# A change to a kernel

A Trainium2 kernel in raw Bass. Each change is traced through the code before it is run; then its result is given, and at the end why.

## The inputs

From the reference program:

~~~python
D_MODEL = 1024
BATCH = 1
SEQ = 256
DEPTH = 2
CHUNK = 64
Q_BLOCK = 128
HEAD_DIM = 64
FOX_HEADS = D_MODEL // (2 * HEAD_DIM)
FOX_WIDTH = FOX_HEADS * HEAD_DIM
DIFF_HEADS = D_MODEL // (4 * HEAD_DIM)
DIFF_V_DIM = 2 * HEAD_DIM
DIFF_QK_WIDTH = DIFF_HEADS * 2 * HEAD_DIM
DIFF_OUT = DIFF_HEADS * DIFF_V_DIM
SWA_Q_HEADS = D_MODEL // (2 * HEAD_DIM)
SWA_KV_HEADS = 2
SWA_GROUP = SWA_Q_HEADS // SWA_KV_HEADS
SWA_WINDOW = 128
SWA_CHUNKS = SWA_WINDOW // CHUNK
SWA_Q_WIDTH = SWA_Q_HEADS * HEAD_DIM
SWA_KV_WIDTH = SWA_KV_HEADS * HEAD_DIM
CHK_HEADS = D_MODEL // (2 * HEAD_DIM)
CHK_WIDTH = CHK_HEADS * HEAD_DIM
CHK_LEFT = 8
CHK_BAND = (CHK_LEFT + 1) * CHUNK
CHK_REL_CLIP = 256
EVEN_WIDTHS = (FOX_WIDTH, FOX_WIDTH, FOX_WIDTH, FOX_HEADS, DIFF_QK_WIDTH, DIFF_QK_WIDTH, DIFF_OUT)
EVEN_IN = 3 * FOX_WIDTH + FOX_HEADS + 2 * DIFF_QK_WIDTH + DIFF_OUT
EVEN_OUT = FOX_WIDTH + DIFF_OUT
ODD_IN = SWA_Q_WIDTH + 2 * SWA_KV_WIDTH + 3 * CHK_WIDTH
T5_BUCKETS = 32
def setup_inputs(seed: int = 0) -> dict:
    key = jax.random.key(seed)
    ks = jax.random.split(key, 24)
    n_even = (DEPTH + 1) // 2
    n_odd = DEPTH // 2
    f32 = jnp.float32
    def nrm(k, shape, sc):
        return jax.random.normal(k, shape, f32) * sc
    inv = D_MODEL ** -0.5
    return {
        'x': nrm(ks[0], (BATCH, SEQ, D_MODEL), 1.0),
        'c': nrm(ks[1], (BATCH, D_MODEL), 1.0),
        't5_bias': nrm(ks[2], (T5_BUCKETS, T5_HEADS), 0.5),
        'norm_mix': 1.0 + nrm(ks[3], (DEPTH, D_MODEL), 0.05),
        'norm_ffn': 1.0 + nrm(ks[4], (DEPTH, D_MODEL), 0.05),
        'w_mod': nrm(ks[5], (DEPTH, D_MODEL, 6 * D_MODEL), 0.5 * inv),
        'b_mod': nrm(ks[6], (DEPTH, 6 * D_MODEL), 0.02),
        'even_w_in': nrm(ks[7], (n_even, D_MODEL, EVEN_IN), inv),
        'even_w_out': nrm(ks[8], (n_even, EVEN_OUT, D_MODEL), EVEN_OUT ** -0.5),
        'fox_f_bias': 3.0 + nrm(ks[9], (n_even, FOX_HEADS), 0.5),
        'diff_lambda': nrm(ks[10], (n_even, 4, HEAD_DIM), 0.1),
        'diff_subln': 1.0 + nrm(ks[11], (n_even, DIFF_V_DIM), 0.05),
        'odd_w_in': nrm(ks[12], (n_odd, D_MODEL, ODD_IN), inv),
        'odd_w_out': nrm(ks[13], (n_odd, ODD_OUT, D_MODEL), ODD_OUT ** -0.5),
        'swa_sinks': nrm(ks[14], (n_odd, SWA_Q_HEADS), 0.5),
        'chunk_rel_bias': nrm(ks[15], (n_odd, 2 * CHK_REL_CLIP + 1, CHK_HEADS), 0.5),
        'peer_w_q': nrm(ks[16], (DEPTH, D_MODEL, PEER_HEADS * PEER_DQ), inv),
        'peer_sub_keys': nrm(ks[17], (DEPTH, PEER_HEADS, 2, PEER_NKEYS, PEER_DQ // 2), (PEER_DQ // 2) ** -0.5),
        'peer_u': nrm(ks[18], (DEPTH, PEER_EXPERTS, D_MODEL), inv),
        'peer_v': nrm(ks[19], (DEPTH, PEER_EXPERTS, D_MODEL), 0.25),
        'final_norm': 1.0 + nrm(ks[20], (D_MODEL,), 0.05),
    }
def setup_inputs(seed=0):
    import zlib
    import numpy as np
    out = dict(_drawn_inputs(seed))
    spreads = {}
    factors = {'norm_mix': 4.233,
     'norm_ffn': 4.187,
     'diff_lambda': 3.19,
     'diff_subln': 5.349,
     'swa_sinks': 64.0,
     'chunk_rel_bias': 3.287}
    for name, (base, spread) in spreads.items():
        noise = np.random.default_rng([zlib.crc32(name.encode()), seed]).standard_normal(out[name].shape)
        drawn = base * np.exp(spread * noise) if base else spread * noise
        out[name] = __import__('jax').numpy.asarray(drawn.astype(out[name].dtype))
    for name, factor in factors.items():
        out[name] = (out[name] * factor).astype(out[name].dtype)
    return out
~~~

## The kernel

This version passes the check below. Parts that the changes do not touch are left out, as marked.

~~~python
import math
from contextlib import ExitStack
import numpy as np
import concourse.bass as bass
from concourse import mybir
ALU = mybir.AluOpType
ACT = mybir.ActivationFunctionType
F32 = mybir.dt.float32
F32R = mybir.dt.float32r
BF16 = mybir.dt.bfloat16
U32 = mybir.dt.uint32
AX_X = mybir.AxisListType.X
P = 128
D = 1024
KT = D // P
T = 256
TT = T // P
LAYERS = 2
HD = 64
CHUNK = 64
MAPS = 16
MAPW = 3 * P
PH = 8
TOPK = 16
NKEY = 128
NMOD = 6 * KT
# ... lines 27 to 30 left out
SPLITS = 2
# ... lines 32 to 36 left out
STREAM = 2 * NKEY
GROUPS = P // 4
# ... lines 39 to 47 stand in the diff
QUERY_STEPS = (38, 20)
MIXED_MODS = 16
MIX_STEP = 3
WQ_RING = 4
WIDE = 4
NCAND = WIDE * TOPK + (TOPK - WIDE) * 4
HALF = D // 2
QK_TILES = (16, 13)
V_WIDTHS = ((512, 512), (512, 128))
Q_TILES = (tuple(range(0, 4)) + tuple(range(8, 12)), tuple(range(0, 4)) + tuple(range(5, 9)))
GATE_COLS = 8
# ... lines 59 to 62 left out
C_ROW = 3 * P
# ... lines 64 to 67 left out
V_AT = QK_AT + 16 * T
BIAS_AT = (V_AT + TT * D, win_cols(1))
S_AT = 0
PT_AT = MAPS * MAPW
WOUT_AT = PT_AT + 4 * MAPW
WQ_AT = WOUT_AT + KT * D
# ... lines 74 to 76 left out
BIG = P * T
WIN_TILES = win_cols(1) // D
# ... lines 79 to 81 left out
Q_VAL, Q_IDX, Q_TOP, Q_POS, Q_REP, Q_CAND, Q_REP2 = 0, 512, 1024, 1280, 1536, 2048, 2560
Q_TMP, Q_IDF, Q_A, Q_B, Q_AF, Q_BF, Q_E, Q_G = 3072, 5120, 5632, 5888, 6144, 6400, 7168, 7424
# ... lines 84 to 119 left out
def value_products(l):
    out = []
    if l == 0:
        out += [(i, i * HD, HD, i // 2, (i % 2) * HD) for i in range(8)]
        out += [(8 + 2 * h, 512 + h * 2 * HD, 2 * HD, 4 + h, 0) for h in range(4)]
    else:
# ... lines 126 to 131 stand in the diff
            return ctx.enter_context(nc.sbuf_tensor(name, shape, dt))
        def sem(name):
            return ctx.enter_context(nc.semaphore(name))
        big = sb("big", [P, BIG])
# ... lines 136 to 141 left out
        hi = sb("hi", [P, SPLITS, D], F32R)
        lo = sb("lo", [P, SPLITS, D], F32R)
# ... lines 144 to 148 left out
        c_all = sb("c_all", [P, D])
        work = sb("work", [P, 4, T])
        stat = sb("stat", [P, 256])
# ... lines 152 to 158 stand in the diff
        first_mods += [big[:, QK_AT + n * D:QK_AT + (n + 1) * D] for n in range(4)]
        first_mods += [raw[:, 2 + n] for n in range(2)]
        first_mods += [big[:, n * D:(n + 1) * D] for n in range(LATE_MODS)]
# ... lines 162 to 164 left out
        bank = [ctx.enter_context(nc.psum_tensor(f"bank{i}", [P, 512], F32)) for i in range(8)]
# ... lines 166 to 168 left out
        row = cst[:, C_ROW:C_ROW + 1]
# ... lines 170 to 183 left out
        ident_bf = par[:, 560:624].bitcast(BF16)
# ... lines 185 to 189 left out
        gsum = stat[:, 160:176]
        grec = stat[:, 176:192]
# ... lines 192 to 197 left out
        pT = big[:, PT_AT:PT_AT + 4 * MAPW].rearrange("p (m n) -> p m n", m=4)
        qk = big[:, QK_AT:QK_AT + 16 * T].rearrange("p (m n) -> p m n", m=16)
        vv = big[:, V_AT:V_AT + TT * D].rearrange("p (m n) -> p m n", m=TT)
# ... lines 201 to 206 left out
        g_store = [nc.dram_tensor(f"g_store{l}", (NKEY * P * SCATTERED, 1), F32, kind="Internal").ap() for l in range(LAYERS)]
        gates = big[:].rearrange("p (j t) -> p j t", j=NKEY)
# ... lines 209 to 220 left out
        def w_v(l, part, k):
            at = QK_TILES[l] * D + (V_WIDTHS[l][0] * KT if part else 0) + k * V_WIDTHS[l][part]
            return big[:, at:at + V_WIDTHS[l][part]]
        def w_gate(k):
            at = QK_TILES[0] * D + sum(V_WIDTHS[0]) * KT + k * GATE_COLS
            return big[:, at:at + GATE_COLS]
        def q_area(at, size, **kw):
            names = list(kw)
            v = big[:, at:at + size]
            return v.rearrange("p (" + " ".join(names) + ") -> p " + " ".join(names), **{k: kw[k] for k in names[:-1]}) if names else v
        q_val = q_area(Q_VAL, 512, t=TT, h=PH, s=2, k=TOPK)
# ... lines 232 to 247 stand in the diff
        x_in = sem("x_in")
# ... lines 249 to 253 left out
        wout_in = sem("wout_in")
# ... lines 255 to 272 left out
        names = ("mod_tile", "qk_act", "qk_dve",
                 "map_ps", "map_max", "neg_ready", "exp_done", "prob_ready", "pt_ps", "pt_copied", "av_ps", "av_copied",
                 "x_mixed",
                 "q_ps", "q_copied",
# ... lines 277 to 283 stand in the diff
            s[0][n] = sem(n)
        for n in ("ph_done", "pl_done", "wh_done", "wl_done", "wt_used"):
# ... lines 286 to 288 left out
        zeroed = sem("zeroed")
# ... lines 290 to 299 left out
        def _(sp):
# ... lines 301 to 310 left out
                    sp.wait_ge(s[0]["mod_tile"], mod_before(n) + 1)
                sp.dma_start(first_mods[mod_slot(n)], a["w_mod"][0, n]).then_inc(wm_in[mod_sem(n)], 16)
            def load_mod1(n, r):
                sp.dma_start(wmod_ring[:, r], a["w_mod"][1, n]).then_inc(wm_in[r], 16)
            for l in range(LAYERS):
# ... lines 316 to 331 left out
                    sp.wait_ge(s[0]["mod_tile"], NMOD)
# ... lines 333 to 349 left out
                for n in range(4, GROUP_AT):
# ... lines 351 to 355 left out
                    if l == 0 and late == 0 and 1 <= m <= MIXED_MODS - MODS:
                        sp.wait_ge(s[1]["mod_tile"], m)
                        load_mod1(m + MODS - 1, (m + MODS - 1) % MODS)
                with sp.Fori(GROUP_AT // 4, NKEY // 4) as i:
                    for r in range(4):
# ... lines 361 to 369 stand in the diff
                for n in range(NKEY, NKEY + 8):
                    sp.wait_ge(s[l]["lo_done"], 2 * n - 6)
                    load_v(n - NKEY, n % 4)
                    if n < NKEY + 6:
# ... lines 374 to 402 stand in the diff
                    clear(1)
# ... lines 404 to 406 left out
            sp.wait_ge(out_done, 16 * KT // 2)
# ... lines 408 to 429 stand in the diff
                q4 = [(4 * D * n, min(4 * D * (n + 1), QK_TILES[l] * D)) for n in range(4)]
                at = QK_TILES[l] * D
                v0, v1 = at + KT * V_WIDTHS[l][0], at + KT * sum(V_WIDTHS[l])
# ... lines 433 to 436 left out
                if l == 0:
                    for n, (b, e) in spans:
                        if n == 0:
                            pool.wait_ge(s[0]["mod_tile"], OPEN_AT)
                            pool.dma_start(big[:, 0:2 * D], w[:, 0:2 * D]).then_inc(win_in[6], 16)
                            pool.wait_ge(s[0]["mod_tile"], EARLY - 1)
                            b = 2 * D
                        if n == 1:
                            pool.wait_ge(s[0]["mod_tile"], EARLY)
                        pool.dma_start(big[:, b:e], w[:, b:e]).then_inc(win_in[n], 16)
                    pool.dma_start(big[:, BIAS_AT[0]:BIAS_AT[0] + nb], a["bias0"]).then_inc(bias_in, 16)
                else:
                    for n, (b, e) in spans:
                        for c in range(b, e, PIECE):
                            pool.wait_ge(s[0]["a_ready"], (c + PIECE) // T)
                            pool.dma_start(big[:, c:c + PIECE], w[:, c:c + PIECE]).then_inc(win_in[n], 16)
                    for c in range(0, nb, PIECE):
                        at = BIAS_AT[1] + c
                        pool.wait_ge(s[0]["a_ready"], (at + PIECE) // T)
# ... lines 456 to 464 stand in the diff
                        pool.dma_start(big[:, KEYS_AT:KEYS_AT + 2 * D], a["keys"][l]).then_inc(keys_in, 16)
                    if h >= WQ_RING:
                        u = 2 * (h - WQ_RING) + 1
                        if 2 <= u < 2 + QUERY_SPLIT[l]:
                            pool.wait_ge(s[l]["o_used"], out_count(l, query_half(u, 1)))
                        else:
                            pool.wait_ge(s[l]["q_ps"], query_tiles(l, u))
                    at = WQ_AT + (h % WQ_RING) * 2 * D
                    pool.dma_start(big[:, at:at + 2 * D], a["w_q"][l, :, h * 2 * D:(h + 1) * 2 * D]).then_inc(wq_in[h % WQ_RING], 16)
                scatter(l)
        @block.tensor
        def _(pe):
            def mm(o, w, x, start=True, stop=True, free=False):
                return nc.tensor.matmul(o, w, x, start=start, stop=stop, skip_group_check=free)
# ... lines 479 to 491 left out
            def project_split():
# ... lines 493 to 525 left out
                for w in range(QK_TILES[1], WIN_TILES):
                    part = 0 if w < WIN_TILES - 1 else 1
                    n = V_WIDTHS[1][part]
                    for h in range(2):
# ... lines 530 to 539 left out
                        pair = 2 * (w - QK_TILES[1]) + h
# ... lines 541 to 545 left out
            def project(l):
                for u in range(QK_UNITS[l]):
# ... lines 548 to 566 left out
                    else:
                        part, t = n // TT, n % TT
# ... lines 569 to 582 left out
            def map_scores(l, i):
                tq, tk, at, _ = attention_maps(l)[i]
# ... lines 585 to 591 left out
            def turn(l, n):
                i = value_products(l)[n][0]
                pe.wait_ge(s[l]["prob_ready"], i // 4 + 1)
                if n >= 2:
                    pe.wait_ge(s[l]["pt_copied"], n - 1)
# ... lines 597 to 612 stand in the diff
                pe.wait_ge(s[l]["qk_dve"], v_n)
                if l == 0:
# ... lines 615 to 626 stand in the diff
                    pe.wait_ge(s[l]["oh_done"], out_count(l, q))
                    pe.wait_ge(s[l]["ol_done"], out_count(l, q))
# ... lines 629 to 666 left out
            def queries(l):
# ... lines 668 to 677 left out
                for h in range(PH):
                    pe.wait_ge(wq_in[h % WQ_RING], 16 * (PH // WQ_RING * l + h // WQ_RING + 1))
                    for side in range(2):
# ... lines 681 to 683 left out
                        if 2 <= u < 2 + QUERY_SPLIT[l]:
                            pe.wait_ge(s[l]["xh_done"], 2 * (l + 1))
                            pe.wait_ge(s[l]["xl_done"], 2 * (l + 1))
                            for half in range(2):
# ... lines 688 to 695 left out
                                last.then_inc(s[l]["o_used"], 1)
                            continue
                        for k in range(KT):
                            if u == 0:
                                pe.wait_ge(norms["h_ready"], KT * (2 * l + 1) + k + 1)
                            last = mm(bank[u % 4][:, 0:T], wq[:, h % WQ_RING, side, k, :], hT[:, k, :], k == 0, k == KT - 1)
                        last.then_inc(s[l]["q_ps"], 1)
# ... lines 703 to 722 stand in the diff
                    if wait:
                        pe.wait_ge(s[l]["s_sum"], n - 3 + WIDE_TILES * l)
# ... lines 725 to 753 left out
                def down(j, r, first=False, end=False):
                    pe.wait_ge(s[l]["ah_done"], j + 1)
                    pe.wait_ge(s[l]["al_done"], j + 1)
                    for h in range(2):
# ... lines 758 to 760 left out
                        for t in range(TT):
# ... lines 762 to 764 left out
                            last = mm(o, a_lo[:, r, tok], hi[:, r, c], False, end, True)
                        last.then_inc(s[l]["w_used"], 1)
                pe.wait_ge(s[l]["xh_done"], 2 * (l + 1))
# ... lines 768 to 778 stand in the diff
                    up(n, n % 2, n >= WIDE_TILES + 2)
# ... lines 780 to 782 left out
                pe.wait_ge(s[l]["s_sum"], WIDE_TILES * (l + 1))
# ... lines 784 to 825 left out
                        pe.wait_ge(s[0]["mod_tile"], n)
# ... lines 827 to 842 left out
        def _(act):
            steps = [0]
            def link(ins):
                steps[0] += 1
                ins.then_inc(act_step, 1)
                act.wait_ge(act_step, steps[0])
# ... lines 849 to 855 stand in the diff
                if q >= 4:
                    act.wait_ge(s[l]["o_used"], out_count(l, q - 4))
                elif l:
                    act.wait_ge(s[1]["wt_used"], 2 * WIN_TILES)
                f(hi[:, q % 4 // 2, (q % 2) * HALF:(q % 2 + 1) * HALF], narrow_half(l, q), ACT.Copy).then_inc(s[l]["oh_done"], 1)
            def upper_y(l, n):
                lo, hi = ((0, 4), (4, 6), (6, 8))[n]
# ... lines 863 to 923 left out
                        act.wait_ge(s[1]["wt_used"], 2 * tiles_for(u))
# ... lines 925 to 966 left out
            for l in range(LAYERS):
# ... lines 968 to 1051 left out
                for h in range(PH):
                    for side in range(2):
# ... lines 1054 to 1067 left out
                        f(qs[:, h % 2, side, :], bank[u % 4][:, 0:T], ACT.Copy).then_inc(s[l]["q_copied"], 1)
# ... lines 1069 to 1074 left out
                copy_keys(PH - 1)
                for n in range(4):
# ... lines 1077 to 1083 stand in the diff
                        wide_step(4 * i + r, r, i)
                gate_exps(0)
                with act.Fori(EXP_AT[0] // 4, WIDE_TILES // 4) as i:
# ... lines 1087 to 1102 left out
                def down_step(j, r, round_):
                    nr, nround = (r + 2) % 4, round_ + (r + 2) // 4 + NKEY // 4
                    for h in range(2):
                        split(NKEY + 2 + j, nr, h, nround)
                    split_a(j + 2, r, nr)
# ... lines 1108 to 1117 left out
        def _(dve):
            steps = [0]
            def link(ins):
                steps[0] += 1
                ins.then_inc(dve_step, 1)
                dve.wait_ge(dve_step, steps[0])
# ... lines 1124 to 1145 left out
                                           mod[l][:, n:n + 1]).then_inc(s[l]["mod_tile"], 1)
            def finish_modulation(l, lo, hi, norms):
                dve.wait_ge(s[l]["mod_tile"], hi)
# ... lines 1149 to 1212 left out
                        dve.wait_ge(s[1]["wt_used"], 2 * tiles_for(u))
# ... lines 1214 to 1272 left out
                v.tensor_tensor(x_lo[:, k], hT[:, k], x_hi[:, k].bitcast(F32), ALU.subtract).then_inc(s[l]["yl_done"], 1)
# ... lines 1274 to 1276 left out
                    dve.wait_ge(s[l]["av_ps"], tile + 1)
# ... lines 1278 to 1312 left out
            def top16(pairs):
                for n, (src, _, val, _) in enumerate(pairs):
                    ins = v.max(val[:, 0:8], src)
                    if n % 2:
                        if n == len(pairs) - 1:
                            link(ins)
                        yield 500
                for src, rep, val, idx in pairs:
                    v.max_index(idx[:, 0:8], val[:, 0:8], src)
                    ins = v.match_replace(rep, val[:, 0:8], src, -3e38)
                    if src is pairs[-1][0]:
                        link(ins)
                    yield 550
                for n, (_, rep, val, _) in enumerate(pairs):
                    ins = v.max(val[:, 8:16], rep)
                    if n % 2:
                        if n == len(pairs) - 1:
                            link(ins)
                        yield 500
                for n, (_, rep, val, idx) in enumerate(pairs):
                    ins = v.max_index(idx[:, 8:16], val[:, 8:16], rep)
                    if n % 2:
# ... lines 1335 to 1363 stand in the diff
                v.tensor_single_scalar(ab[2], pos, 2, ALU.logical_shift_right)
                yield 400
                v.tensor_single_scalar(ab[3], pos, 3, ALU.bitwise_and)
                link(v.tensor_scalar(far, pos, float(WIDE * TOPK), None, ALU.is_ge))
                yield 400
                v.tensor_tensor(d1, ab[2], ab[0], ALU.subtract)
                link(v.tensor_tensor(d2, ab[3], ab[1], ALU.subtract))
                yield 500
                v.scalar_tensor_tensor(out=d1, in0=d1, scalar=float(WIDE - WIDE * TOPK // 4), in1=far, op0=ALU.add, op1=ALU.mult)
# ... lines 1373 to 1403 stand in the diff
                    dve.wait_ge(s[l]["hi_done"], 2 * n + h + 1)
                    c = slice(h * HALF, (h + 1) * HALF)
                    v.tensor_tensor(lo[:, r % 2, c], raw[:, r, c], hi[:, r % 2, c].bitcast(F32), ALU.subtract).then_inc(s[l]["lo_done"], 1)
                def one_hot(g, r, wait=True):
                    if wait:
                        dve.wait_ge(s[l]["hot_used"], g - 1)
                    v.tensor_tensor(hot[r % 2][:, 0], iota.unsqueeze(1).to_broadcast([P, 4, P]),
                                    pick[:, 0, bass.ds(4 * g, 4)].unsqueeze(2).to_broadcast([P, 4, P]), ALU.is_equal)
                    for n in range(4):
# ... lines 1413 to 1418 stand in the diff
                        .then_inc(s[l]["a_ready"], 1)
                def lower_a(j, r, b):
                    dve.wait_ge(s[l]["ah_done"], j + 1)
                    v.tensor_tensor(a_lo[:, r % 2, :], back[:, b, :], a_hi[:, r % 2, :].bitcast(F32), ALU.subtract).then_inc(s[l]["al_done"], 1)
                def next_modulation(n, i, r, step):
# ... lines 1424 to 1430 left out
                    if step == 2:
                        half(1).then_inc(s[1]["mod_tile"], 1)
                    if step == 3:
                        dve.wait_ge(s[1]["mod_tile"], n + 1)
                        v.tensor_tensor(mod[1][:, bass.ds(n, 1)], tile_sum[:, 2 * r:2 * r + 1], tile_sum[:, 2 * r + 1:2 * r + 2], ALU.add)\
                            .then_inc(mod_kept, 1)
                def mixed_modulation(n):
                    r = n % MODS
                    dve.wait_ge(wm_in[r], 16 * (wm1_at[r] + n // MODS + 1))
# ... lines 1440 to 1453 stand in the diff
                        ns -= next(left, ns)
                for u in range(4, 2 + QUERY_SPLIT[l]):
                    for half in range(2):
                        lower_out(l, query_half(u, half))
                        if u >= 5:
                            advance(500)
                for n in range(QUERY_STEPS[l]):
                    advance(500)
                    if QUERY_STEPS[l] - n in (8, 4):
# ... lines 1463 to 1465 left out
                def sum_halves(n):
                    dve.wait_ge(s[l]["s_half"], n + 1 + WIDE_TILES * l)
                    v.tensor_tensor(work[:, n % 4, :], bank[n % 4][:, 0:T], work[:, n % 4, :], ALU.add).then_inc(s[l]["s_sum"], 1)
# ... lines 1469 to 1477 left out
                for _ in left:
# ... lines 1479 to 1485 stand in the diff
                        lower(GROUP_AT + g, g, half)
# ... lines 1487 to 1492 left out
                with dve.Fori((GROUP_AT + GROUPS) // 4, NKEY // 4) as i:
                    for r in range(4):
# ... lines 1495 to 1501 stand in the diff
                    for half in range(2):
                        lower(NKEY + n, n, half)
                    lower_a(n, n, n)
                def down_step(j, r, round_, mods=None):
                    weigh(j + 2, (r + 2) % 4, round_ + (r + 2) // 4)
                    for half in range(2):
                        lower(NKEY + 2 + j, (r + 2) % 4, half)
# ... lines 1509 to 1530 stand in the diff
            link(v.tensor_scalar(silu8, silu8, 1.0, None, ALU.add))
            link(v.reciprocal(silu8, silu8))
            v.tensor_tensor(silu8, c8, silu8, ALU.mult).then_inc(silu_ready, 1)
# ... lines 1534 to 1536 left out
            for l in range(LAYERS):
# ... lines 1538 to 1551 left out
                if l == 0:
                    dve.wait_ge(par_in, 16)
                    for n in range(2):
                        ins = v.tensor_tensor_reduce(stat[:, n * HD:(n + 1) * HD], lam_in[:, 2 * n, :], lam_in[:, 2 * n + 1, :], 1.0, 0.0,
# ... lines 1556 to 1587 left out
                    v.tensor_tensor(x_lo[:, c], hT[:, c], x_hi[:, c].bitcast(F32), ALU.subtract).then_inc(s[l]["xl_done"], 1)
# ... lines 1589 to 1651 left out
        moving_of(w, r(1024, 1536)), moving_of(w, r(2568, 3080)), moving_of(w, r(1536, 1544))], axis=1)
    w = i["odd_w_in"][0]
    heads = np.concatenate([r(h * HD, (h + 1) * HD) for h in order])
    arrays["w_in1"] = np.concatenate([
        tiles_of(w, np.concatenate([heads, r(512, 640), r(768, 1280), r(1280, 1792)])),
        moving_of(w, r(1792, 2304)), moving_of(w, r(640, 768))], axis=1)
    rows = np.concatenate([heads, r(512, 1024)])
    arrays["w_out"] = np.stack([tiles_of(i["even_w_out"][0], r(D)), tiles_of(i["odd_w_out"][0][rows], r(D))])
# ... lines 1660 to 1678 left out
~~~

## The check

Each version is built for the chip and then run in the instruction-level simulator with its race detector on. The run must end, and the outputs must be finite and agree with the reference within bounds. A version can fail by a data race, a semaphore race, a deadlock, NaN or inf, wrong values, a read of memory that it has not written, or a refusal by the build. The simulator fills memory that was never written with NaN and refuses most reads of bytes that still belong to an earlier tile.

## Change 1, to the kernel above

~~~diff
--- before.py
+++ after.py
@@ -39,9 +39,9 @@
 GROUP_AT = 68
 SCATTERED = T - P
 EXP_AT = (16, 60)
-FAR_PLACES_AT = (4, 9)
-SUM_AT = 24
-GATE_LOADS = 16
+FAR_PLACES_AT = ((0, 9), (0, 15))
+SUM_AT = (24, 28)
+GATE_PIECE = 4
 ZERO_COLS = 512
 WIDE_TILES = 56
 QUERY_SPLIT = (10, 12)
@@ -126,6 +126,9 @@
         out += [(i, 512 + (i % 2) * HD, HD, i // 2, (i % 2) * HD) for i in range(8)]
         out += [(8 + h, h * HD, HD, 4 + h // 2, (h % 2) * HD) for h in range(8)]
     return out
+def value_units(l):
+    prods = value_products(l)
+    return [[n for n in range(len(prods)) if prods[n][3] == tile] for tile in range(KT)]
 def build(nc, a, out):
     with ExitStack() as ctx:
         def sb(name, shape, dt=F32):
@@ -152,7 +155,7 @@
         zero = sb("zero", [P, ZERO_COLS])
         far_at = sb("far_at", [P, PH * TOPK], U32)
         far_gate = sb("far_gate", [P, PH * TOPK])
-        far_tmp = sb("far_tmp", [P, PH * TOPK // 2])
+        far_tmp = sb("far_tmp", [P, PH * TOPK])
         pick = wmod_ring[:, 2, 0:3 * P].rearrange("p (a t) -> p a t", a=3)
         first_mods = [wmod_ring[:, n] for n in range(MODS)]
         first_mods += [big[:, V_AT + n * D:V_AT + (n + 1) * D] for n in range(TT)]
@@ -232,16 +235,16 @@
         q_idx = q_area(Q_IDX, 512, t=TT, h=PH, s=2, k=TOPK).bitcast(U32)
         q_top = q_area(Q_TOP, 256, t=TT, h=PH, k=TOPK)
         q_pos = q_area(Q_POS, 256, t=TT, h=PH, k=TOPK).bitcast(U32)
-        q_rep = q_area(Q_REP, 512, s=2, t=TT, n=NKEY)
-        q_cand = q_area(Q_CAND, TT * NCAND, t=TT, n=NCAND)
-        q_rep2 = q_area(Q_REP2, TT * NCAND, t=TT, n=NCAND)
+        q_rep = q_area(Q_REP, 512, s=2, i=2, n=NKEY)
+        q_cand = q_area(Q_CAND, 2 * NCAND, i=2, n=NCAND)
+        q_rep2 = q_area(Q_REP2, 2 * NCAND, i=2, n=NCAND)
         q_key = q_area(Q_KEY, PH * 512, h=PH, s=2, t=TT, n=NKEY)
         q_hot = [big[:, Q_HOT + D * n:Q_HOT + D * (n + 1)].bitcast(BF16).rearrange("p (a h k) -> p a h k", h=PH, k=TOPK) for n in range(4)]
         q_hots = big[:, Q_HOT:Q_HOT + 4 * D].bitcast(BF16).rearrange("p (t s a h k) -> p t s a h k", t=TT, s=2, h=PH, k=TOPK)
-        q_idf = q_area(Q_IDF, 512, w=2, t=TT, h=PH // 2, s=2, k=TOPK)
+        q_idf = q_area(Q_IDF, 512, t=TT, h=PH, s=2, k=TOPK)
         q_ab = [q_area(at, 256).bitcast(U32) for at in (Q_A, Q_B, Q_TMP, Q_TMP + 256)]
         q_tmp = [q_area(Q_TMP + 256 * n, 256) for n in (2, 3, 4)]
-        q_abf = [q_area(at, 256, w=2, t=TT, n=P // 2) for at in (Q_AF, Q_BF)]
+        q_abf = [q_area(at, 256, t=TT, n=P) for at in (Q_AF, Q_BF)]
         q_e = q_area(Q_E, 256, t=TT, h=PH, k=TOPK)
         q_g = q_area(Q_G, 256, t=TT, h=PH, k=TOPK)
         const_in = sem("const_in")
@@ -277,7 +280,7 @@
                  "hot_ready", "hot_used", "g_copied", "hi_done", "lo_done", "w_used",
                  "s_gelu", "a_ready", "ah_done", "al_done")
         s = [{n: sem(f"{n}_{l}") for n in names} for l in range(LAYERS)]
-        for n in ("s_half", "s_sum", "oh_done", "ol_done", "o_used", "yh_done", "yl_done", "xh_done", "xl_done", "gate_max", "gate_exp", "pick_ready", "pick_ps", "far_ps", "far_ready", "far_done", "far_in",
+        for n in ("s_half", "s_sum", "oh_done", "ol_done", "o_used", "yh_done", "yl_done", "xh_done", "xl_done", "gate_max", "gate_exp", "pick_ready", "pick_ps", "far_ps", "far_ready", "far_done", "far_in0", "far_in1",
                   "e_act", "e_dve", "eT_ps", "x_done", "key_ps", "key_copied", "sel_ready", "pick_copied"):
             s[0][n] = s[1][n] = sem(n)
         for n in ("cum_ready", "fox_ps", "fox_map", "sub_sq", "sub_ps", "sub_rec", "sub_root", "sub_y", "sub_wide", "mix_ready", "qk_ps"):
@@ -361,9 +364,15 @@
                         sp.wait_ge(s[l]["lo_done"], 8 * i + 2 * r - 6)
                         load_u(4 * i + r, r)
                         spill(4 * i + r - 6, (r + 2) % 4)
+                def load_gates(n, r):
+                    sp.dma_start(gates[:, bass.ds(GATE_PIECE * n, GATE_PIECE), P:T],
+                                 g_store[l].rearrange("(j p t) o -> p j (t o)", j=NKEY, p=P)[:, bass.ds(GATE_PIECE * n, GATE_PIECE)]).then_inc(s[l][f"far_in{r}"], 16)
                 sp.wait_ge(s[l]["hot_used"], GROUPS)
                 for r in range(STAGES):
                     fetch(r, r, 0, False)
+                sp.wait_ge(s[l]["far_done"], 16 * TOPK * PH * (l + 1))
+                sp.wait_ge(s[l]["pick_copied"], l + 1)
+                load_gates(0, 0)
                 if l == 0:
                     for r in range(2):
                         load_mod1(MIXED_MODS + r, (MIXED_MODS + r) % 2)
@@ -374,29 +383,29 @@
                         spill(n - 6, (n - 6) % 4)
                     if n >= NKEY + 3:
                         fetch(n - NKEY + 1, (n + 1) % 4, 1 if n < NKEY + 7 else 2)
+                    if n % GATE_PIECE == 0:
+                        m = (n - NKEY) // GATE_PIECE
+                        load_gates(m + 1, 1 - m)
                 def down_loads(j, i, r, fetches=True):
                     sp.wait_ge(s[l]["lo_done"], STREAM - 6 + 2 * j)
                     load_v(j, r)
                     if fetches:
                         fetch(j + 1, (r + 1) % 4, i + (1 if r == 3 else 0))
-                if l == 0:
-                    with sp.Fori(1, NKEY // 8 - 1) as i:
-                        for r in range(8):
-                            down_loads(8 * i + r, 2 * i + r // 4, r % 4)
-                            if r % 4 == 2:
-                                sp.wait_ge(s[1]["mod_tile"], 2 * i + r // 4 + MIXED_MODS - 1)
-                                load_mod1(2 * i + r // 4 + MIXED_MODS, r // 4)
+                with sp.Fori(1, NKEY // 8 - 1) as i:
                     for r in range(8):
-                        down_loads(NKEY - 8 + r, NKEY // 4 - 2 + r // 4, r % 4, r < 7)
-                        if r % 4 == 2:
-                            sp.wait_ge(s[1]["mod_tile"], NMOD - 3 + r // 4)
-                            load_mod1(NMOD - 2 + r // 4, r // 4)
-                else:
-                    with sp.Fori(2, NKEY // 4 - 1) as i:
-                        for r in range(4):
-                            down_loads(4 * i + r, i, r)
-                    for r in range(4):
-                        down_loads(NKEY - 4 + r, NKEY // 4 - 1, r, r < 3)
+                        down_loads(8 * i + r, 2 * i + r // 4, r % 4)
+                        if r % GATE_PIECE == 0:
+                            load_gates(2 * i + r // GATE_PIECE + 1, 1 - r // GATE_PIECE)
+                        if l == 0 and r % 4 == 2:
+                            sp.wait_ge(s[1]["mod_tile"], 2 * i + r // 4 + MIXED_MODS - 1)
+                            load_mod1(2 * i + r // 4 + MIXED_MODS, r // 4)
+                for r in range(8):
+                    down_loads(NKEY - 8 + r, NKEY // 4 - 2 + r // 4, r % 4, r < 7)
+                    if r == 0:
+                        load_gates(NKEY // GATE_PIECE - 1, 1)
+                    if l == 0 and r % 4 == 2:
+                        sp.wait_ge(s[1]["mod_tile"], NMOD - 3 + r // 4)
+                        load_mod1(NMOD - 2 + r // 4, r // 4)
                 sp.wait_ge(s[l]["lo_done"], 2 * STREAM)
                 sp.dma_start(raw[:, 0:2].rearrange("p a n -> p (a n)"), x_store).then_inc(x_back, 16)
                 if l == 0:
@@ -408,22 +417,15 @@
         @block.gpsimd
         def _(pool):
             def scatter(l):
+                pool.wait_ge(s[l]["far_ready"], 2 * (l + 1))
+                pool.wait_ge(zeroed, 16 * (l + 1))
                 for h in range(PH):
-                    if h % 4 == 0:
-                        pool.wait_ge(s[l]["far_ready"], 4 * l + 2 * (h // 4 + 1))
-                    if h == 0:
-                        pool.wait_ge(zeroed, 16 * (l + 1))
-                    else:
+                    if h:
                         pool.wait_ge(s[l]["far_done"], 16 * TOPK * (PH * l + h))
                     for k in range(TOPK):
                         c = h * TOPK + k
                         pool.indirect_dma_start(g_store[l], bass.IndirectOffsetOnAxis(ap=far_at[:, c:c + 1], axis=0), far_gate[:, c:c + 1], None,
                                                 compute_op=ALU.add).then_inc(s[l]["far_done"], 16)
-                pool.wait_ge(s[l]["far_done"], 16 * TOPK * PH * (l + 1))
-                pool.wait_ge(s[l]["pick_copied"], l + 1)
-                for n in range(GATE_LOADS):
-                    j = slice(n * NKEY // GATE_LOADS, (n + 1) * NKEY // GATE_LOADS)
-                    pool.dma_start(gates[:, j, P:T], g_store[l].rearrange("(j p t) o -> p j (t o)", j=NKEY, p=P)[:, j]).then_inc(s[l]["far_in"], 16)
             nc.gpsimd.memset(zero[:], 0.0).then_inc(zero_ready, 1)
             for l in range(LAYERS):
                 w = a[f"w_in{l}"]
@@ -456,9 +458,13 @@
                         pool.dma_start(big[:, at:at + PIECE], a["bias1"][:, c:c + PIECE]).then_inc(bias_in, 16)
                 if l == 0:
                     pool.wait_ge(s[0]["qk_ps"], QK_UNITS[0])
+                    pool.dma_start(big[:, WOUT_AT:WOUT_AT + KT * D], a["w_out"][0]).then_inc(wout_in, 16)
                 else:
+                    for m in range(KT):
+                        at = WOUT_AT + m * D
+                        pool.wait_ge(s[1]["wt_used"], 2 * ((at + D - 1) // D + 1))
+                        pool.dma_start(big[:, at:at + D], a["w_out"][1, :, m * D:(m + 1) * D]).then_inc(wout_in, 16)
                     pool.wait_ge(s[1]["wt_used"], 2 * WIN_TILES)
-                pool.dma_start(big[:, WOUT_AT:WOUT_AT + KT * D], a["w_out"][l]).then_inc(wout_in, 16)
                 for h in range(PH):
                     if h == 1:
                         pool.wait_ge(s[l]["map_max"], 2 * MAPS)
@@ -597,16 +603,17 @@
                 for c in range(3):
                     last = nc.tensor.transpose(bank[4 + n % 2][:, c * P:(c + 1) * P], scores[:, i, c * P:(c + 1) * P], ident)
                 last.then_inc(s[l]["pt_ps"], 1)
-            def values(l, n):
-                _, col, w, tile, at = value_products(l)[n]
-                pe.wait_ge(s[l]["pt_copied"], n + 1)
+            def values(l, unit):
+                heads = [value_products(l)[n] for n in unit]
+                tile = heads[0][3]
+                pe.wait_ge(s[l]["pt_copied"], unit[-1] + 1)
                 if tile >= 2:
                     pe.wait_ge(s[l]["av_copied"], tile - 1)
-                o = bank[6 + tile % 2][at:at + w, 0:T]
-                mm(o, vv[:, 0, col:col + w], pT[:, n % 4, 0:T], True, False)
-                last = mm(o[:, P:T], vv[:, 1, col:col + w], pT[:, n % 4, T:MAPW], False, True)
-                if at + w == P:
-                    last.then_inc(s[l]["av_ps"], 1)
+                for n, (_, col, w, _, at) in zip(unit, heads):
+                    mm(bank[6 + tile % 2][at:at + w, 0:T], vv[:, 0, col:col + w], pT[:, n % 4, 0:T], True, False)
+                for n, (_, col, w, _, at) in zip(unit, heads):
+                    last = mm(bank[6 + tile % 2][at:at + w, P:T], vv[:, 1, col:col + w], pT[:, n % 4, T:MAPW], False, True)
+                last.then_inc(s[l]["av_ps"], 1)
             def attend(l):
                 a_n, v_n = unit_counts(l)
                 pe.wait_ge(s[l]["qk_act"], a_n)
@@ -615,12 +622,13 @@
                     for i in range(MAPS):
                         map_scores(l, i)
                     warm(6, 2)
-                prods = value_products(l)
-                for n in range(len(prods)):
-                    turn(l, n)
-                    if n:
-                        values(l, n - 1)
-                values(l, len(prods) - 1)
+                units = value_units(l)
+                for i, unit in enumerate(units):
+                    for n in unit:
+                        turn(l, n)
+                    if i:
+                        values(l, units[i - 1])
+                values(l, units[-1])
             def mixer_out(l):
                 def half(q):
                     m, h = OUT_HALVES[q]
@@ -703,20 +711,20 @@
                     if h:
                         sub_scores(h - 1)
                 sub_scores(PH - 1)
-            def far_sums(l, w):
+            def far_sums(l):
                 pe.wait_ge(ident_ready, 1)
-                pe.wait_ge(s[l]["sel_ready"], 2 * TOPK * (2 * l + w + 1))
+                pe.wait_ge(s[l]["sel_ready"], 2 * TOPK * (2 * l + 1))
                 for side in range(2):
-                    o = bank[6][:, (2 * w + side) * 64:(2 * w + side + 1) * 64]
+                    o = bank[6][:, side * P:(side + 1) * P]
                     for k in range(TOPK):
-                        last = mm(o, ident_bf, q_hot[2 + side][:, k, 4 * w:4 * w + 4].rearrange("p h k -> p (h k)"), k == 0, k == TOPK - 1)
+                        last = mm(o, ident_bf, q_hot[2 + side][:, k].rearrange("p h k -> p (h k)"), k == 0, k == TOPK - 1)
                 last.then_inc(s[l]["far_ps"], 1)
             def picks(l):
-                far_sums(l, 1)
+                pe.wait_ge(s[l]["sel_ready"], 2 * TOPK * (2 * l + 2))
                 for side in range(2):
                     for k in range(TOPK):
                         mm(bank[7][:, side * P:(side + 1) * P], q_hot[side][:, k].rearrange("p h k -> p (h k)"), ident_bf, k == 0, k == TOPK - 1)
-                pe.wait_ge(s[l]["pick_ready"], 2 * l + 2)
+                pe.wait_ge(s[l]["pick_ready"], l + 1)
                 nc.tensor.transpose(bank[7][:, 2 * P:3 * P], q_g[:, 0].rearrange("p h k -> p (h k)"), ident).then_inc(s[l]["pick_ps"], 1)
             def experts(l):
                 def wide(n, r, wait=True):
@@ -768,11 +776,11 @@
                 pe.wait_ge(s[l]["xl_done"], 2 * (l + 1))
                 for r in range(4):
                     wide(r, r, False)
-                with pe.Fori(1, SUM_AT // 4) as i:
+                with pe.Fori(1, SUM_AT[l] // 4) as i:
                     for r in range(4):
                         wide(4 * i + r, r)
-                far_sums(l, 0)
-                with pe.Fori(SUM_AT // 4, WIDE_TILES // 4) as i:
+                far_sums(l)
+                with pe.Fori(SUM_AT[l] // 4, WIDE_TILES // 4) as i:
                     for r in range(4):
                         wide(4 * i + r, r)
                 for n in range(WIDE_TILES, GROUP_AT - 2):
@@ -849,7 +857,7 @@
             f = nc.scalar.activation
             def split_out(l, q):
                 if q < len(OUT_HALVES):
-                    act.wait_ge(wout_in, 16 * (l + 1))
+                    act.wait_ge(wout_in, 16 * (1 + l * KT))
                 else:
                     head = 1 + (q - len(OUT_HALVES)) // 4
                     act.wait_ge(wq_in[head % WQ_RING], 16 * (PH // WQ_RING * l + head // WQ_RING + 1))
@@ -1077,7 +1085,7 @@
                     wide_step(n, n, 0, False, n >= 1)
                 def gate_exps(w):
                     act.wait_ge(s[l]["gate_max"], 2 * l + w + 1)
-                    c = q_e[:, :, 4 * w:4 * w + 4]
+                    c = q_e[:, 1 - w]
                     f(c, c, ACT.Exp).then_inc(s[l]["gate_exp"], 1)
                 with act.Fori(1, EXP_AT[0] // 4) as i:
                     for r in range(4):
@@ -1335,29 +1343,28 @@
                         if n == len(pairs) - 1:
                             link(ins)
                         yield 550
-            def retrieve_head(l, h):
-                dve.wait_ge(s[l]["key_copied"], PH * l + h + 1)
-                yield from top16([(q_key[:, h, side, t, :], q_rep[:, side, t, :],
-                                   q_val[:, t, h, side, :], q_idx[:, t, h, side, :]) for side in range(2) for t in range(TT)])
+            def retrieve_heads(l, t, h):
+                pair = slice(h, h + 2)
+                dve.wait_ge(s[l]["key_copied"], PH * l + h + 2)
+                yield from top16([(q_key[:, h + i, side, t, :], q_rep[:, side, i, :],
+                                   q_val[:, t, h + i, side, :], q_idx[:, t, h + i, side, :]) for side in range(2) for i in range(2)])
                 edge = WIDE * TOPK
                 for lo, hi, n, area in ((0, WIDE, TOPK, q_cand[:, :, 0:edge]), (WIDE, TOPK, 4, q_cand[:, :, edge:NCAND])):
-                    ins = v.tensor_tensor(area.rearrange("p t (a b) -> p t a b", b=n),
-                                          q_val[:, :, h, 0, lo:hi].unsqueeze(3).to_broadcast([P, TT, hi - lo, n]),
-                                          q_val[:, :, h, 1, 0:n].unsqueeze(2).to_broadcast([P, TT, hi - lo, n]), ALU.add)
+                    ins = v.tensor_tensor(area.rearrange("p i (a b) -> p i a b", b=n),
+                                          q_val[:, t, pair, 0, lo:hi].unsqueeze(3).to_broadcast([P, 2, hi - lo, n]),
+                                          q_val[:, t, pair, 1, 0:n].unsqueeze(2).to_broadcast([P, 2, hi - lo, n]), ALU.add)
                 link(ins)
                 yield 500
-                yield from top16([(q_cand[:, t, :], q_rep2[:, t, :], q_top[:, t, h, :], q_pos[:, t, h, :])
-                                  for t in range(TT)])
-            def choose(l, w):
-                hs = slice(4 * w, 4 * w + 4)
-                c = slice(64 * w, 64 * w + 64)
-                def part(area):
-                    return area[:, 0:P].rearrange("p (t n) -> p t n", t=TT)
-                v.tensor_tensor(q_e[:, :, hs], q_top[:, :, hs], q_top[:, :, hs, 0:1].to_broadcast([P, TT, 4, TOPK]), ALU.subtract)\
+                yield from top16([(q_cand[:, i, :], q_rep2[:, i, :], q_top[:, t, h + i, :], q_pos[:, t, h + i, :])
+                                  for i in range(2)])
+            def choose(l, t):
+                def flat(area):
+                    return area[:, t].rearrange("p h k -> p (h k)")
+                v.tensor_tensor(q_e[:, t], q_top[:, t], q_top[:, t, :, 0:1].to_broadcast([P, PH, TOPK]), ALU.subtract)\
                     .then_inc(s[l]["gate_max"], 1)
-                pos = q_pos[:].rearrange("p t h k -> p t (h k)")[:, :, c]
-                far, d1, d2 = [part(x) for x in q_tmp]
-                ab = [part(x) for x in q_ab]
+                pos = flat(q_pos)
+                far, d1, d2 = [x[:, 0:P] for x in q_tmp]
+                ab = [x[:, 0:P] for x in q_ab]
                 v.tensor_single_scalar(ab[0], pos, 4, ALU.logical_shift_right)
                 yield 400
                 v.tensor_single_scalar(ab[1], pos, 15, ALU.bitwise_and)
@@ -1373,31 +1380,29 @@
                 link(v.tensor_tensor(d2, d2, far, ALU.mult))
                 yield 500
                 for n, d in ((0, d1), (1, d2)):
-                    v.tensor_tensor(q_abf[n][:, w], d, ab[n], ALU.add)
-                link(v.tensor_copy(q_idf[:, w], q_idx[:, :, hs]))
+                    v.tensor_tensor(q_abf[n][:, t], d, ab[n], ALU.add)
+                link(v.tensor_copy(q_idf[:, t], q_idx[:, t]))
                 yield 600
                 for side in range(2):
                     for k in range(TOPK):
-                        v.scalar_tensor_tensor(out=q_hots[:, :, side, k, hs], in0=q_abf[side][:, w].rearrange("p t (h k) -> p t h k", k=TOPK), scalar=float(k),
-                                               in1=q_idf[:, w, :, :, side, k:k + 1].to_broadcast([P, TT, 4, TOPK]),
+                        v.scalar_tensor_tensor(out=q_hots[:, t, side, k], in0=q_abf[side][:, t].rearrange("p (h k) -> p h k", k=TOPK), scalar=float(k),
+                                               in1=q_idf[:, t, :, side, k:k + 1].to_broadcast([P, PH, TOPK]),
                                                op0=ALU.is_equal, op1=ALU.mult).then_inc(s[l]["sel_ready"], 1)
                         if k % 2:
                             yield 500
-                dve.wait_ge(s[l]["gate_exp"], 2 * l + w + 1)
-                total = gsum.rearrange("p (t h) -> p t h", t=TT)[:, :, hs]
-                share = grec.rearrange("p (t h) -> p t h", t=TT)[:, :, hs]
-                link(v.reduce_sum(total, q_e[:, :, hs], axis=AX_X))
+                dve.wait_ge(s[l]["gate_exp"], 2 * l + 2 - t)
+                total = gsum.rearrange("p (t h) -> p t h", t=TT)[:, t]
+                share = grec.rearrange("p (t h) -> p t h", t=TT)[:, t]
+                link(v.reduce_sum(total, q_e[:, t], axis=AX_X))
                 link(v.reciprocal(share, total))
-                v.tensor_tensor(q_g[:, 0, hs], q_e[:, 0, hs], share[:, 0].unsqueeze(2).to_broadcast([P, 4, TOPK]), ALU.mult)\
-                    .then_inc(s[l]["pick_ready"], 1)
-                v.tensor_tensor(far_gate[:, c].rearrange("p (h k) -> p h k", k=TOPK), q_e[:, 1, hs],
-                                share[:, 1].unsqueeze(2).to_broadcast([P, 4, TOPK]), ALU.mult).then_inc(s[l]["far_ready"], 1)
+                o = far_gate[:].rearrange("p (h k) -> p h k", k=TOPK) if t else q_g[:, 0]
+                v.tensor_tensor(o, q_e[:, t], share.unsqueeze(2).to_broadcast([P, PH, TOPK]), ALU.mult)\
+                    .then_inc(s[l]["far_ready" if t else "pick_ready"], 1)
                 yield 700
-            def far_places(l, w):
-                dve.wait_ge(s[l]["far_ps"], 2 * l + w + 1)
-                o = bank[6][:, 2 * w * 64:2 * (w + 1) * 64].rearrange("p (s n) -> p s n", s=2)
-                link(v.tensor_scalar(far_tmp[:], o[:, 1], float(P * SCATTERED), row, ALU.mult, ALU.add))
-                v.scalar_tensor_tensor(out=far_at[:, 64 * w:64 * w + 64], in0=o[:, 0], scalar=float(SCATTERED), in1=far_tmp[:],
+            def far_places(l):
+                dve.wait_ge(s[l]["far_ps"], l + 1)
+                link(v.tensor_scalar(far_tmp[:], bank[6][:, P:2 * P], float(P * SCATTERED), row, ALU.mult, ALU.add))
+                v.scalar_tensor_tensor(out=far_at[:], in0=bank[6][:, 0:P], scalar=float(SCATTERED), in1=far_tmp[:],
                                        op0=ALU.mult, op1=ALU.add).then_inc(s[l]["far_ready"], 1)
             def experts(l):
                 def lower(n, r, h):
@@ -1413,6 +1418,8 @@
                         ins = v.tensor_scalar(hot[r % 2][:, 1, n, :], iota, pick[:, 1, bass.ds(4 * g + n, 1)],
                                               pick[:, 2, bass.ds(4 * g + n, 1)], ALU.is_equal, ALU.mult)
                     ins.then_inc(s[l]["hot_ready"], 1)
+                def gates_in(i, r):
+                    dve.wait_ge(s[l][f"far_in{r}"], 16 * (i + 1) + 16 * l * (NKEY // GATE_PIECE // 2))
                 def weigh(j, b, round_):
                     dve.wait_ge(s_in[b], 16 * (round_ + 1) + 16 * l * (NKEY // STAGES))
                     v.tensor_tensor(back[:, b, :], back[:, b, :], gates[:, bass.ds(j, 1), :].rearrange("p a t -> p (a t)"), ALU.mult)\
@@ -1440,14 +1447,14 @@
                     v.tensor_tensor_reduce(wmod_ring[:, r, :], wmod_ring[:, r, :], c_all[:], 1.0, 0.0, ALU.mult, ALU.add,
                                            mod[1][:, n:n + 1]).then_inc(s[1]["mod_tile"], 1)
                 def retrieval():
-                    for h in range(PH):
-                        for n, took in enumerate(retrieve_head(l, h)):
-                            yield took
-                            if (h, n) == FAR_PLACES_AT:
-                                far_places(l, 0)
-                                yield 400
-                        if h % 4 == 3:
-                            yield from choose(l, h // 4)
+                    for t in (1, 0):
+                        for h in range(0, PH, 2):
+                            for n, took in enumerate(retrieve_heads(l, t, h)):
+                                yield took
+                                if (t, h, n) == (0, *FAR_PLACES_AT[l]):
+                                    far_places(l)
+                                    yield 400
+                        yield from choose(l, t)
                 left = retrieval()
                 def advance(ns):
                     while ns > 0:
@@ -1479,7 +1486,6 @@
                     pass
                 dve.wait_ge(s[l]["pick_ps"], l + 1)
                 v.tensor_copy(pick[:].rearrange("p a b -> p (a b)"), bank[7][:, 0:3 * P]).then_inc(s[l]["pick_copied"], 1)
-                far_places(l, 1)
                 dve.wait_ge(s[l]["pick_copied"], l + 1)
                 for g in range(4):
                     for half in range(2):
@@ -1495,7 +1501,7 @@
                         for half in range(2):
                             lower(4 * i + r, r, half)
                 dve.wait_ge(s[l]["g_copied"], GROUPS)
-                dve.wait_ge(s[l]["far_in"], 16 * GATE_LOADS * (l + 1))
+                gates_in(0, 0)
                 for n in range(2):
                     weigh(n, n, 0)
                 for n in range(2):
@@ -1509,22 +1515,20 @@
                     lower_a(j + 2, r, (r + 2) % 4)
                     if mods:
                         next_modulation(*mods)
-                if l == 0:
-                    with dve.Fori(0, NKEY // 8 - 1) as i:
-                        for r in range(8):
-                            at = r // 4
-                            down_step(8 * i + r, r % 4, 2 * i + at, (2 * i + at + MIXED_MODS, i, at, r % 4))
-                    for r in range(6):
-                        j = NKEY - 8 + r
-                        down_step(j, r % 4, j // 4, (NMOD - 2 + r // 4, NKEY // 8 - 1, r // 4, r % 4))
+                with dve.Fori(0, NKEY // 8 - 1) as i:
+                    for r in range(8):
+                        at = r // 4
+                        if r % 4 == 2:
+                            gates_in(i + at, 1 - at)
+                        down_step(8 * i + r, r % 4, 2 * i + at, (2 * i + at + MIXED_MODS, i, at, r % 4) if l == 0 else None)
+                for r in range(6):
+                    j = NKEY - 8 + r
+                    if r == 2:
+                        gates_in(NKEY // 8 - 1, 1)
+                    down_step(j, r % 4, j // 4, (NMOD - 2 + r // 4, NKEY // 8 - 1, r // 4, r % 4) if l == 0 else None)
+                if l == 0:
                     for step in range(2, 4):
                         next_modulation(NMOD - 1, NKEY // 8 - 1, 1, step)
-                else:
-                    with dve.Fori(0, NKEY // 4 - 1) as i:
-                        for r in range(4):
-                            down_step(4 * i + r, r, i)
-                    for r in range(2):
-                        down_step(NKEY - 4 + r, r, NKEY // 4 - 1)
             dve.wait_ge(const_in, 16)
             v.tensor_copy(ident_bf, ident).then_inc(ident_ready, 1)
             dve.wait_ge(silu_e, 1)
~~~

### Trace

1. Hunks in order.
- Constants: FAR_PLACES_AT and SUM_AT become per layer; GATE_PIECE=4 replaces GATE_LOADS=16.
- value_units groups products by output tile. far_tmp grows 64 to 128 columns.
- q_rep, q_cand, q_rep2, q_idf and q_abf get new axis names at the same sizes.
- Semaphore far_in splits into far_in0 and far_in1.
- SP: load_gates plus new waits; one 8-step loop serves both layers.
- Pool: scatter waits once for `far_ready` and loses its gate loads; w_out of layer 1 comes in eight pieces.
- PE: values per unit (banks 6, 7), far_sums once (bank 6), picks (bank 7).
- ACT: wout_in count; gate_exps uses `q_e[:, 1 - w]`.
- DVE: retrieval by token half, choose(l, t), far_places once, gates_in, merged down loop.

2. Areas. q_rep is 2·2·128=512. NCAND=64+48=112, so q_cand is 224 from 2048, below Q_REP2=2560. q_idf is 2·8·2·16=512 from 5120, ending at Q_A=5632. q_abf is 256 each. Sizes are unchanged; far_tmp adds 256 bytes, and the full SBUF sum cannot be formed here.

3. pT ring. Layer 1 order: turn 0,1,2,3, values(0,1), turn 4,5, values(2,3), and so on. Could copy 4 overwrite slot 0 too early? Its source exists only after turn 4, which PE issues after values(0,1); the Trainium skill's tensor-engine page says matmuls start and complete in program order. Layer 0 tail: turn 8 follows values(4,5), turn 9 follows values(6,7), turn 10 follows values(8). Slots 0, 1, 2 are free each time.

4. Could PE and the copiers block? values(0,1) needs turn 3, which needs pt_copied 2, and itself needs pt_copied 2. For tile t at most copies 0..2t+1 are needed, so a copier that takes tile t after those copies moves on. prob_ready: turn 5 before tile 1 needs batch 2, as turn 4 did before. av_ps still rises once per tile, 8 per layer.

5. Two open groups in one bank. Head A starts on partitions 0-63, head B on 64-127, then both accumulate columns P:T. Does B's start clear A's bits? The Trainium skill's PSUM page makes the zero region bank × written quadrants, and calls groups in different quadrants independent. A keeps its bits. How finely the group check looks is not printed; nothing shown refuses this.

6. w_out, layer 1. m=0: at=7680, (7680+1023)//1024+1=9, wait 18: tiles 0..8 used, and columns 7680..8703 lie in tiles 7 and 8. m=7: at=14848, wait 32, tiles 0..15, end 15871. This needs wt_used to count tiles in order; the QK part of project_split is left out, while the V part runs w upward. The full wait `2 * WIN_TILES` still precedes w_q. wout_in: layer 0 reaches 16; layer 1 reaches 16+128=144=16·(1+8), all pieces, so the shared count is safe.

7. Retrieval yields: top16 on four pairs gives 2+4+2+2=10, then one, then 1+2+1+1=5; indices 0..15. Both (0,0,9) and (0,0,15) exist, so far_places runs once per layer.

8. First retrieval wait is now key_copied 8l+2, met first at u=5. Does PE need DVE beyond u=5 first? Head 2 is u=4,5, both already lowered, and sub_scores(1) follows head 2. ACT's copy_keys placement inside the head loop is left out; the printed `copy_keys(PH - 1)` after the loop fits one head of lag, which needs no u=6. By then at most 9 steps are taken before lower_out ends, still inside pair 0. Later pairs wait 4, 6, 8, after all split units have been lowered.

9. Choose. sel_ready: t=1 brings 32, t=0 brings 64. far_sums waits 32(2l+1) and reads q_hot[2], q_hot[3], which are t=1 in `(t s a h k)`. picks waits 32(2l+2), reading q_hot[0], q_hot[1]. gate_max 2l+1 goes with w=0, `q_e[:, 1]`; gate_exp wait is 2l+1 for t=1 and 2l+2 for t=0. pick_ready l+1 follows q_g. far_ready gets one from choose(1), one from far_places: 2(l+1). All agree. The links before ab, d and abf reads remain, each covering earlier DVE writes.

10. far_sums in bank 6, columns 0:128 and 128:256: side 0 finishes before side 1's start clears bits, so no sum is lost. far_places reads after far_ps; each instruction has one PSUM input. DVE emits hot_ready after far_places, so group work follows the read.

11. Can far_sums and far_places deadlock? PE at tile 24 (layer 0) awaits 32 selections; DVE must finish them before sum_halves(24). Steps up to there equal the old ones: four units of 16 plus the same choose. Layer 1 waits at 28, giving DVE more time. far_places must come after the sums that wide(27) needs, s_sum 24 within the layer; it has moved 6 steps later. Layer 1 has about 29 steps before wide; selections end near step 56 and far_places near 73. The old placement at 24 demands at least about 2.3 steps a tile, and total work over 56 tiles suggests about 2.6: tile 28 lies after 21 and far_places near 28, past 24. The advance size is left out, so this stays an estimate.

12. Gate pieces. SP: 0 up front; n=128 gives 1, n=132 gives 2; i=1 gives 3, 4; i=14 gives 29, 30; tail gives 31. All 32, parity matching r.
DVE: gates_in(0,0) before rows 0-3; i=0,r=2 gives piece 1 before weigh(4); r=6 piece 2 before weigh(8); i=14,r=6 piece 30; tail r=2 piece 31 before weigh(124). Layer offset 256=16·16.

13. Can two loads on one semaphore mix? Piece 2 waits lo_done 258; DVE passes gates_in(0,0) at 256. Piece 2i+1 waits 250+16i; DVE passed piece 2i-1 at 248+16i. Piece 2i+2 waits 258+16i; piece 2i was passed at 256+16i. Tail: 490 against 488. Each issue strictly follows the previous wait.

14. Do the loads reach live bytes? The moved waits, far_done full and pick_copied, precede load 0; pick_copied follows pick_ps and all retrieval. ACT's near copies are covered by g_copied, and far columns are disjoint. Pool's layer-1 weights overwrite row j only after a_ready j+1, hence after that piece landed. The scatter does not depend on SP's later loads, so SP's wait ends.

15. Down loop, layer 1: j=0..119 then 120..125, last weigh(127,3,31); SP's j=8..127 and fetch rounds equal the old ones. Modulation is guarded by `l == 0`.

16. No printed fault. The riskiest access is the piecewise gate load into big, closed by `if n % GATE_PIECE == 0` after the lo_done wait and by gates_in. What remains open is the layer-1 far_places position and the open group pair. The forecast is a pass.

Verdict before the run: it passes the check (chance of passing: 77 in 100).

### Result

The version deadlocked.

~~~text
DeadlockException: Deadlock detected!
simulate(): machine quiescent with 34 timeline(s) still parked — deadlock:
  core 0 I-10587: parked on SemWait { wait: SyncWait { sync_type: semaphore, id: 226, ant_name: Some("key_copied"), wait_mode: sem_ge_imm, wait_value: Some(2), wait_reg: None }, receive_overhead_ns: 7 }
  core 0 I-153: parked on SemWait { wait: SyncWait { sync_type: semaphore, id: 166, ant_name: Some("q_ps_0"), wait_mode: sem_ge_imm, wait_value: Some(6), wait_reg: None }, receive_overhead_ns: 0 }
  core 0 I-1569: parked on SemWait { wait: SyncWait { sync_type: semaphore, id: 207, ant_name: Some("o_used"), wait_mode: sem_ge_imm, wait_value: Some(24), wait_reg: None }, receive_overhead_ns: 8 }
  core 0 I-3286: parked on SemWait { wait: SyncWait { sync_type: semaphore, id: 206, ant_name: Some("ol_done"), wait_mode: sem_ge_imm, wait_value: Some(24), wait_reg: None }, receive_overhead_ns: 29 }
[cut]
~~~

## Trying a fix

The vector engine is parked on `key_copied` 2. The change set that count: `retrieve_heads` waits for `PH * l + h + 2`, two heads instead of one. The tensor engine is parked on `ol_done` 24, likely half 1 of u=5 (`out_count` is left out). `if u >= 5` calls `advance(500)` after half 0, before `lower_out` of half 1. Head 1's scores come from `sub_scores(1)`, after head 2 (u=4, 5), so each engine awaits the other. `o_used` 24 and `q_ps_0` 6 likely follow; the list is cut. Step 8 overlooked that half. A repair must start retrieval one head later: u=7 shifts the old wait by two units, independently of where `copy_keys` stands. `QUERY_STEPS` returns four displaced steps to layer 0 and two to layer 1.

~~~diff
--- before.py
+++ after.py
@@ -46,5 +46,5 @@
 WIDE_TILES = 56
 QUERY_SPLIT = (10, 12)
-QUERY_STEPS = (38, 20)
+QUERY_STEPS = (42, 22)
 MIXED_MODS = 16
 MIX_STEP = 3
@@ -1463,5 +1463,5 @@
                     for half in range(2):
                         lower_out(l, query_half(u, half))
-                        if u >= 5:
+                        if u >= 7:
                             advance(500)
                 for n in range(QUERY_STEPS[l]):
~~~

After half 0 of u=7, head 2 is fully lowered, so `sub_scores(1)` can run. Ten or fourteen advances remain in the split loop, fewer than the pair's 16, so the next key wait follows all lowering. Layer 0 keeps 52 steps before the wide tiles; layer 1 has 36 instead of 38, which moves `far_places` later but leaves less room before `gate_exps(0)`. Left-out advance sizes, and the work at 8 and 4 remaining steps, could still hide a deadlock. Chance of passing: 66 in 100.

The patched version passed the check.

The run confirms that starting retrieval at u=7 cures the fault; the patched version was not run on a chip. It gives up four early advances in each layer. "A repair must start retrieval one head later" is too strong: u=6 also lies past head 2's lowering, though it was not run, and whether it suffices depends on where `copy_keys` stands, which is left out. The `QUERY_STEPS` edit is unproven alone, and its sizes rest on left-out lines.

## Why change 1 failed

The rule comes from the code: DVE must not enter a wait that only later work in its own stream can release. Before the change the same advance waited only for head 0's keys, whose `sub_scores(0)` follows u=2 and u=3, ahead of this loop. A chip would hang too: the Trainium skill's page on debugging hangs lists unsatisfiable waits as a cause.

The trace in hindsight. Step 8 went wrong. It asked the right question, then said of u=4 and u=5 "both already lowered", treating a unit as lowered whole. Listing DVE's order around the first `advance(500)`, half by half, against `sub_scores(h - 1)` would have closed the cycle.

The same slip spoiled the count "at most 9 steps". Each advance there takes one yield, of 500 or 550, so the failing version has 14 in layer 0 and 18 in layer 1. In layer 1, call 17 would enter the second pair before u=13 half 1 is lowered, so step 8's "after all split units have been lowered" is false there too.

Step 11's "about 29 steps" should be 18+20=38, or 14+22=36 in the patched version. Its estimate is unsound, though the patched version keeps `FAR_PLACES_AT` and passes.

Step 16's "No printed fault" is false: the `advance(500)` after half 0 of u=5, the raised wait and `sub_scores(h - 1)` are all printed.

To carry over. When a change raises a wait, here inside work interleaved through a generator, write out the waiting engine's instructions around each call that can meet it, at the loop's finest level (halves here). Then check that the producer of the new count needs nothing that this engine issues later.
